# A change to a kernel

A Trainium2 kernel in Tile. Each change is traced through the code before it is run; then its result is given, and at the end why.

## The inputs

From the reference program:

~~~python
D_MODEL = 2048
BATCH = 1
SEQ = 512
DEPTH = 1
CHUNK = 64
MIX_WIDTH = D_MODEL
POOL_WIDTH = MIX_WIDTH // 2
POOL_WINDOWS = (2, 4, 8, 16)
POOL_GROUP = POOL_WIDTH // len(POOL_WINDOWS)
HGRN_WIDTH = MIX_WIDTH - POOL_WIDTH
HGRN_HEAD_DIM = 128
HGRN_HEADS = HGRN_WIDTH // HGRN_HEAD_DIM
IN_WIDTH = POOL_WIDTH + 4 * HGRN_WIDTH
D_FF = 4 * D_MODEL
EPS = 1e-6
kernel_name = "hybrid_pool_hgrn2_sandwich_block"
_drawn_inputs = setup_inputs
def setup_inputs(seed: int = 0) -> dict:
    key = jax.random.key(seed)
    ks = jax.random.split(key, 16)
    f32 = jnp.float32
    nrm = lambda k, s, sc: jax.random.normal(k, s, f32) * sc
    gain = lambda k, s: 1.0 + 0.05 * jax.random.normal(k, s, f32)
    return {
        "x": jax.random.normal(ks[0], (BATCH, SEQ, D_MODEL), f32),
        "w_in": nrm(ks[1], (DEPTH, D_MODEL, IN_WIDTH), D_MODEL ** -0.5),
        "pool_w": nrm(ks[2], (DEPTH, len(POOL_WINDOWS), POOL_GROUP, POOL_GROUP), POOL_GROUP ** -0.5),
        "pool_b": nrm(ks[3], (DEPTH, len(POOL_WINDOWS), POOL_GROUP), 0.02),
        "pool_scale": gain(ks[4], (DEPTH, POOL_WIDTH)),
        "lb_logits": nrm(ks[5], (DEPTH + 1, HGRN_WIDTH), 0.5),
        "hgrn_norm_w": gain(ks[6], (DEPTH, HGRN_WIDTH)),
        "w_out": nrm(ks[7], (DEPTH, MIX_WIDTH, D_MODEL), MIX_WIDTH ** -0.5),
        "norm_mix_pre": gain(ks[8], (DEPTH, D_MODEL)),
        "norm_mix_post": gain(ks[9], (DEPTH, D_MODEL)),
        "norm_mlp_pre": gain(ks[10], (DEPTH, D_MODEL)),
        "norm_mlp_post": gain(ks[11], (DEPTH, D_MODEL)),
        "w_mlp_in": nrm(ks[12], (DEPTH, D_MODEL, D_FF), D_MODEL ** -0.5),
        "w_mlp_out": nrm(ks[13], (DEPTH, D_FF, D_MODEL), D_FF ** -0.5),
    }
def setup_inputs(seed=0):
    import zlib
    import numpy as np
    out = dict(_drawn_inputs(seed))
    spreads = {}
    factors = {'pool_b': 5.34}
    for name, (base, spread) in spreads.items():
        noise = np.random.default_rng([zlib.crc32(name.encode()), seed]).standard_normal(out[name].shape)
        drawn = base * np.exp(spread * noise) if base else spread * noise
        out[name] = __import__('jax').numpy.asarray(drawn.astype(out[name].dtype))
    for name, factor in factors.items():
        out[name] = (out[name] * factor).astype(out[name].dtype)
    return out
~~~

## The kernel

This version passes the check below. Parts that the changes do not touch are left out, as marked.

~~~python
from contextlib import ExitStack
import concourse.bass as bass
import concourse.tile as tile
from concourse import mybir
from concourse.masks import make_identity
from concourse._compat import with_exitstack
F32 = mybir.dt.float32
F32R = mybir.dt.float32r
U32 = mybir.dt.uint32
AF = mybir.ActivationFunctionType
ALU = mybir.AluOpType
AX = mybir.AxisListType
PSUM = bass.MemoryType.PSUM
P = 128
T = 512
NT = T // P
D = 2048
DFF = 8192
HW = 1024
EPS = 1e-6
PAD = 16
LEVELS = (1, 2, 4, 8, 16, 32, 64)
# ... lines 23 to 43 left out
):
# ... lines 45 to 48 left out
    const = ctx.enter_context(tc.tile_pool(name="const", bufs=1))
    small = ctx.enter_context(tc.tile_pool(name="small", bufs=2))
    pairs = ctx.enter_context(tc.tile_pool(name="pairs", bufs=6))
    wraw = ctx.enter_context(tc.tile_pool(name="wraw", bufs=2))
    wspl = ctx.enter_context(tc.tile_pool(name="wspl", bufs=2))
    dram = ctx.enter_context(tc.tile_pool(name="dram", bufs=1, space=bass.MemoryType.DRAM))
    psg_pool = tc.tile_pool(name="psg", bufs=4, space=PSUM)
    psg = psg_pool.__enter__()
    pss_pool = tc.tile_pool(name="pss", bufs=4, space=PSUM)
    pss = pss_pool.__enter__()
    hg = tc.tile_pool(name="hg", bufs=1)
    hgp = hg.__enter__()
    late = {}
    def junk_tile(shape, name, kind=F32):
        if "tp2" in late:
            return late["tp2"].tile(shape, kind, tag="junk", bufs=1, name=name)
        return hgp.tile(shape, kind, tag="junk", bufs=2, name=name)
    x2_dram = dram.tile([T, D], F32, name="x2_dram")
    h1_dram = dram.tile([DFF // 512, 2, P, 4, 256], F32, name="h1_dram")
    mix_dram = dram.tile([2, 2, 2, P, 4, 256], F32, name="mix_dram")
    sum_dram = {(n2, i, e): dram.tile([P, 4, 512], F32, name=f"ws{n2}{i}{e}")
                for n2 in range(2) for e in range(2) for i in (5, 6, 4, 7)}
    ident = const.tile([P, P], F32, name="ident")
    make_identity(nc, ident)
    ones = const.tile([P, P], F32, name="ones")
    nc.gpsimd.memset(ones, 1.0)
    ones_r = hgp.tile([P, P], F32R, name="ones_r")
    nc.vector.tensor_copy(ones_r, ones)
    masks = {}
    for m in LEVELS[:-2]:
        nb = 64 // m
        mk = hgp.tile([P, nb, m], F32, tag="mask_all", name=f"mask{m}")
        nc.gpsimd.memset(mk, 1.0)
        nc.gpsimd.affine_select(out=mk, in_=mk, compare_op=ALU.is_ge, fill=0.0,
                                base=0, pattern=[[-2 * m, nb], [0, m]], channel_multiplier=1)
        nc.gpsimd.affine_select(out=mk, in_=mk, compare_op=ALU.is_ge, fill=0.0,
                                base=m - 1, pattern=[[2 * m, nb], [0, m]], channel_multiplier=-1)
        masks[m] = hgp.tile([P, 16 // m, m], F32, name=f"qmask{m}")
        for r in range(0, P, 32):
            nc.gpsimd.tensor_copy(masks[m][r:r + 32], mk[r:r + 32, r // (2 * m):(r + 32) // (2 * m)])
    near_id = hgp.tile([P, 32], F32, name="near_id")
    for r in range(0, P, 32):
        nc.gpsimd.tensor_copy(near_id[r:r + 32], ident[r:r + 32, r:r + 32])
    edge = {}
    for w in (2, 4, 8, 16):
        e = hgp.tile([P, w], F32, name=f"edge{w}")
        for c in range(w):
            nc.gpsimd.memset(e[:, c:c + 1], float(w) / float(c + 1))
        edge[w] = e
    voff = {"npre": 0, "mpre": 16, "hnw": 32, "pscale": 40, "lb0": 48, "lb1": 56, "pb": 64}
    vec = const.tile([P, 72], F32, name="vec")
    nc.sync.dma_start(vec, vecs)
    neg_hnw = const.tile([P, 8], F32, name="neg_hnw")
    nc.gpsimd.tensor_scalar(out=neg_hnw, in0=vec[:, 32:40], scalar1=-1.0, scalar2=None, op0=ALU.mult)
    eps_t = const.tile([P, 1], F32, name="eps_t")
    nc.vector.memset(eps_t, 4.0 * EPS)
    warm = const.tile([P, 1], F32, name="warm")
    nc.scalar.activation(out=warm, in_=ones[:, 0:1], func=AF.Sqrt)
    def vcol(nm, i):
        return vec[:, voff[nm] + i:voff[nm] + i + 1]
    def vcols(nm, n):
        return vec[:, voff[nm]:voff[nm] + n]
    def rsqrt_tiny(dst, m_ap, n):
        s = small.tile([P, n], F32, name="rs_s")
        nc.scalar.activation(out=s, in_=m_ap, func=AF.Sqrt)
        nc.vector.reciprocal(out=dst, in_=s)
        t = small.tile([P, n], F32, name="rs_t")
        nc.vector.tensor_tensor(out=t, in0=dst, in1=dst, op=ALU.mult)
        nc.vector.tensor_tensor(out=t, in0=t, in1=m_ap, op=ALU.mult)
        nc.vector.tensor_scalar(out=t, in0=t, scalar1=-0.5, scalar2=1.5, op0=ALU.mult, op1=ALU.add)
        nc.vector.tensor_tensor(out=dst, in0=dst, in1=t, op=ALU.mult)
    def mean_eps(dst, ss, n):
        nc.vector.tensor_scalar(out=dst, in0=ss, scalar1=1.0 / n, scalar2=EPS, op0=ALU.mult, op1=ALU.add)
    def row_bcast(dst, col):
# ... lines 123 to 126 left out
        else:
            parts, left = [small.tile([P, NT], F32R, name=f"rb_c{k}") for k in range(2)], ones_r
# ... lines 129 to 135 left out
        ps = pss.tile([P, T], F32, tag="s", name="rb_ps")
        for k, dg in enumerate(dgs):
            nc.tensor.matmul(ps, left, dg.rearrange("p a b -> p (a b)"), start=k == 0, stop=k == len(dgs) - 1)
        nc.scalar.copy(out=dst, in_=ps)
    class Clock:
        def __init__(self):
            self.tasks = []
        def add(self, gen, wait=0):
            self.tasks.append([wait, gen])
        def tick(self):
            for tk in list(self.tasks):
                if tk[0] > 0:
                    tk[0] -= 1
                if tk[0] == 0:
                    try:
                        tk[0] = next(tk[1])
                    except StopIteration:
                        self.tasks.remove(tk)
        def drain(self):
            while self.tasks:
                self.tick()
# ... lines 157 to 161 left out
    def w_dma(pieces=1):
        g = w_dma_gen(pieces)
        if pieces > 1:
            return g
        next(g, None)
    def w_dma_gen(pieces):
        i = wnext["dma"]
        if i >= len(wlist):
            if behind["dma"]:
                behind["dma"].pop(0)()
            return
        wnext["dma"] += 1
        ap, br, bc = wlist[i]
        raw = wraw.tile([P, 4, 512], F32, tag="raw", name=f"wr{i}")
        src = ap[br, bc]
        wtiles[i] = raw
        n = 4 // pieces
        for k in range(0, 4, n):
            nc.sync.dma_start(raw[:, k:k + n, :], src[:, k:k + n, :])
            yield
    def plain_block(n2, a, b, e):
        return w_out[2 + e if a == 1 else e, 2 * n2 + b - 1]
    def flat_block(t):
        return t.rearrange("p a b -> p (a b)")
    def sum_steps(n2):
        for i, src, plus in ((5, (1, 1), (1, 2)), (6, 5, (2, 2)), (4, 6, (2, 1)), (7, (2, 2), (1, 2))):
            for e in range(2):
                s_ = sum_dram[n2, src, e] if type(src) is int else plain_block(n2, *src, e)
                yield nc.sync.dma_start(flat_block(sum_dram[n2, i, e]), flat_block(s_), max_dma_last_dim=2048)
            for e in range(2):
                yield nc.gpsimd.dma_start(flat_block(sum_dram[n2, i, e]), flat_block(plain_block(n2, *plus, e)),
                                          accum_op=ALU.add, max_dma_last_dim=2048)
    def all_sums():
        for n2 in range(2):
            yield from sum_steps(n2)
    weight_sums = all_sums()
    def w_split_gen(pieces):
        i = wnext["split"]
        if i >= len(wlist):
            if behind["split"]:
                yield from behind["split"].pop(0)()
            return
        wnext["split"] += 1
        raw = wtiles[i]
        hi = wspl.tile([P, 4, 512], F32R, tag="hi", name=f"wh{i}")
        lo = wspl.tile([P, 4, 512], F32R, tag="lo", name=f"wl{i}")
# ... lines 208 to 216 left out
    def w_split(pieces=2):
        for _ in w_split_gen(pieces):
            pass
    def new_pair(nm):
        t = pairs.tile([P, 2, 4, 512], F32R, tag="pp", name=nm)
        return t[:, 0], t[:, 1]
    unit_no = [0]
    def take_unit():
        i = unit_no[0]
        unit_no[0] += 1
        while wnext["split"] <= i:
            w_split()
            w_dma()
        return wtiles.pop(i)
    def first_block(banks, act, w, kt):
        (ah, al), (wh, wl) = act, w
        for oi, (l, r) in enumerate(((wh, ah), (wh, al), (wl, ah))):
            for j in range(4):
                nc.tensor.matmul(banks[j], l[:, kt, j * P:(j + 1) * P], r[:, kt, :], start=oi == 0, stop=False)
# ... lines 236 to 248 left out
    def new_banks(name):
        return [psg.tile([P, 512], F32, tag="g", name=f"{name}_{j}") for j in range(4)]
# ... lines 251 to 339 left out
    NC = DFF // 512
    xT = [new_pair(f"xT{u}") for u in range(4)]
    ss_x = const.tile([P, NT, 2], F32, name="ss_x")
    rstd1 = const.tile([P, NT], F32, name="rstd1")
    rbc = const.tile([P, T], F32, name="rbc")
    xts = []
    for u in range(4):
        xt = hgp.tile([P, NT, 512], F32, tag=("Q", "K", "V", "ST")[u], name=f"xt{u}")
# ... lines 348 to 357 left out
    for k in range(2):
        xr = pairs.tile([P, 2, D], F32, tag="pp", name=f"xrow{k}")
        for t in range(2):
            x_rows.append(xr[:, t])
    def load_rows(*ts):
        for t in ts:
            nc.sync.dma_start(x_rows[t], x2d[t * P:(t + 1) * P, :])
    def keep_warm(n):
        ps = pss.tile([P, P], F32, tag="s", name="warm_ps")
        for _ in range(n):
            nc.tensor.matmul(ps, ident, ones, start=True, stop=True)
    keep_warm(10)
    def feed_x(u, kt):
        ph, pl = xT[u]
        src = xts[u][:, kt, :]
        gain = vcol("npre", u * 4 + kt)
        if (u, kt) == (0, 0):
            nc.vector.tensor_scalar(out=ph[:, kt, :], in0=src, scalar1=gain, scalar2=None, op0=ALU.mult)
        else:
            nc.scalar.activation(out=ph[:, kt, :], in_=src, func=AF.Copy, scale=gain)
        nc.vector.scalar_tensor_tensor(out=pl[:, kt, :], in0=src, scalar=gain, in1=ph[:, kt, :].bitcast(F32),
                                       op0=ALU.mult, op1=ALU.subtract)
    def norm1():
        for t in range(4):
            for h in range(2):
                half = x_rows[t][:, h * 1024:(h + 1) * 1024]
                nc.scalar.activation(out=half, in_=half, func=AF.Square, accum_out=ss_x[:, t, h:h + 1])
        ssr = small.tile([P, NT], F32, name="ssr")
        nc.vector.tensor_reduce(out=ssr, in_=ss_x, axis=AX.X, op=ALU.add)
        mean_eps(ssr, ssr, D)
        rsqrt_tiny(rstd1, ssr, NT)
        return row_bcast(rbc, rstd1)
    lbv = hgp.tile([P, 8], F32, name="lbv")
    nomlb = hgp.tile([P, 8], F32, name="nomlb")
    omlb = hgp.tile([P, 8], F32, name="omlb")
    def lower_bound_task():
        mx = small.tile([P, 8], F32, name="lb_mx")
        e0 = small.tile([P, 8], F32, name="lb_e0")
        e1 = small.tile([P, 8], F32, name="lb_e1")
# ... lines 397 to 407 left out
    MX = {}
    def mixed_room(nm):
        MX[nm] = pairs.tile([P, 2, 8, 256], F32R, tag="pp", name=f"mx{nm}")
    def mixed(i, e):
        nm, h = {(1, 0): ("12a", 0), (2, 0): ("12a", 1), (4, 0): ("4", 0), (4, 1): ("4", 1),
                 (1, 1): ("12b", 0), (2, 1): ("12b", 1)}[i, e]
        return MX[nm][:, :, 4 * h:4 * h + 4]
    def stash(c, q, k, src, scales, room=None):
        sg = (junk_tile([P, 512], "signed") if room is None else room).rearrange("p (t s) -> p t s", t=2)
        for t in range(2):
            nc.scalar.activation(out=sg[:, t], in_=src[:, t * 256:(t + 1) * 256], func=AF.Copy,
                                 scale=scales[(t + 1 + q) % 2])
        nc.scalar.dma_start(mix_dram[c, q].rearrange("t p k s -> p t k s")[:, :, k, :], sg)
    def pool_chunk(c, tags):
        st = {}
        UW = PAD + T
        def evac(j, bank):
            if j == 0:
                st["U"] = hgp.tile([P, 4, UW], F32, tag=tags[0], name=f"pu{c}")
                nc.gpsimd.memset(st["U"][:, :, 0:PAD], 0.0)
                st["pw"] = hgp.tile([P, 2, 2, 256], F32, tag="ST", name=f"pw{c}")
                nc.sync.dma_start(st["pw"], pool_w[0, 2 * c:2 * c + 2].rearrange("g (ct p) o -> p g ct o", p=P))
            if c:
                nc.vector.tensor_tensor(out=st["U"][:, j, PAD:], in0=bank, in1=rbc, op=ALU.mult)
            else:
                nc.scalar.copy(out=st["U"][:, j, PAD:], in_=bank)
        def task():
            U = st["U"]
# ... lines 436 to 439 left out
            A = hgp.tile([P, 4, UW], F32, tag=tags[1], name=f"pa{c}")
            B = hgp.tile([P, 4, UW], F32, tag=tags[2], name=f"pb{c}")
            def add(dst, src, sh, lo, sl):
                nc.vector.tensor_tensor(out=dst[:, sl, lo:], in0=src[:, sl, lo:], in1=src[:, sl, lo - sh:UW - sh],
                                        op=ALU.add)
            def diff(g, w, s):
                sl = slice(2 * g, 2 * g + 2)
                nc.vector.tensor_tensor(out=s[:, sl, PAD:PAD + w], in0=s[:, sl, PAD:PAD + w],
                                        in1=edge[w].unsqueeze(1).to_broadcast([P, 2, w]), op=ALU.mult)
                nc.vector.scalar_tensor_tensor(out=s[:, sl, PAD:], in0=s[:, sl, PAD:], scalar=1.0 / w,
                                               in1=U[:, sl, PAD:], op0=ALU.mult, op1=ALU.subtract)
            lo2, hi2 = slice(0, 2), slice(2, 4)
            pw = hgp.tile([P, 2, 2, 2, 256], F32R, tag="K", name=f"ps{c}")
# ... lines 453 to 457 left out
            def split(g, sl, s):
                nc.scalar.copy(out=dh, in_=s[:, sl, PAD:])
                nc.vector.tensor_tensor(out=dl, in0=s[:, sl, PAD:], in1=dh.bitcast(F32), op=ALU.subtract)
            def maps(g):
                for o in range(2):
                    ps = pss.tile([P, 512], F32, tag="s", name="pps")
                    for ct in range(2):
                        wh, wl = (pw[:, k, g, ct, o * P:(o + 1) * P] for k in range(2))
                        nc.tensor.matmul(ps, wh, dh[:, ct], start=ct == 0, stop=False)
                        nc.tensor.matmul(ps, wh, dl[:, ct], start=False, stop=False)
                        nc.tensor.matmul(ps, wl, dh[:, ct], start=False, stop=ct == 1)
                    j = 2 * g + o
                    y = U[:, j, PAD:]
                    nc.vector.tensor_scalar(out=y, in0=ps, scalar1=vcol("pb", 4 * c + j),
                                            scalar2=vcol("pscale", 4 * c + j), op0=ALU.add, op1=ALU.mult)
                    if c == 0:
# ... lines 474 to 508 left out
    class Hgrn:
        def __init__(self, c):
            self.c = c
        def evac_f(self, j, bank):
            if j == 0:
                self.F = hgp.tile([P, 4, T], F32, tag="F", name=f"F{self.c}")
            nc.vector.tensor_tensor(out=self.F[:, j, :], in0=bank, in1=rbc, op=ALU.mult)
        def gates(self):
            self.K = hgp.tile([P, 4, T], F32, tag="K", name=f"K{self.c}")
# ... lines 518 to 528 left out
        def evac_q(self, j, bank):
            if j == 0:
                self.Q = hgp.tile([P, 4, T], F32, tag="Q", name=f"Q{self.c}")
            nc.vector.tensor_tensor(out=self.Q[:, j, :], in0=bank, in1=rbc, op=ALU.mult)
            if j == 0:
                clock.add(chain(self.scores, self.states), 2)
        def evac_v(self, t, bank):
            if t == 0:
                self.V = hgp.tile([P, NT, 512], F32, tag="V", name=f"V{self.c}")
            nc.scalar.activation(out=self.V[:, t, :], in_=bank, func=AF.Copy, scale=rstd1[:, t:t + 1])
        def evac_g(self, t, bank):
            if t == 0:
                self.G = hgp.tile([P, NT, 512], F32, tag="K", name=f"G{self.c}")
            nc.scalar.activation(out=self.G[:, t, :], in_=bank, func=AF.Sigmoid, scale=rstd1[:, t:t + 1])
        def scores(self):
            F, Q, K = self.F, self.Q, self.K
            self.ST = hgp.tile([P, 4, NT, P], F32, tag="ST", name=f"ST{self.c}")
            self.near = hgp.tile([P, 4, NT, 32], F32, tag="near", name=f"near{self.c}")
            pr = hgp.tile([P, 4, T], F32, tag="V", name=f"pr{self.c}")
            def near_sums(pr, n):
                ps = pss.tile([P, 4, NT, n], F32, tag="s", name="cps")
                for h in range(4):
                    src = pr[:, h].rearrange("p (w r x) -> p r w x", w=NT, r=4)
                    for r in range(4):
                        rs = slice(32 * r, 32 * r + 32)
                        nc.tensor.matmul(ps[rs, h], ones[:, 0:32], src[:, r], start=True, stop=True)
                return ps.rearrange("p h w x -> p (h w) x")
            for hp in range(2):
                hs = slice(2 * hp, 2 * hp + 2)
# ... lines 558 to 567 left out
            self.merge_near(1, next1.unsqueeze(3))
            nc.gpsimd.memset(self.ST, 0.0)
            self.decay(1, slice(0, 4))
            yield 2
# ... lines 572 to 576 left out
        def level(self, m):
            Q, K = self.Q, self.K
# ... lines 579 to 582 left out
            for h in range(4):
                if h % nh == 0:
                    tiles.append(pss.tile([P, nh, NT, nb, i], F32, tag="s", name="lps"))
# ... lines 586 to 596 left out
            if m <= 16:
                self.merge_near(m, tiles[0].rearrange("p h w b i -> p (h w) b i"))
                return
            for k, ps in enumerate(tiles):
                dst = self.ST[:, nh * k:nh * k + nh].rearrange("p h w t -> p (h w) t")
                src = ps.rearrange("p h w b i -> p (h w) (b i)")
                for r in range(0, P, 2 * m):
                    rs = slice(r, r + m)
                    nc.scalar.copy(out=dst[rs, :, r + m:r + 2 * m], in_=src[rs])
        def merge_near(self, m, src):
            dst = self.near.rearrange("p h w (b two i) -> p (h w) b two i", two=2, i=m)
            nc.vector.copy_predicated(dst[:, :, :, 1, :],
                                      masks[m].bitcast(U32).unsqueeze(1).to_broadcast([P, 16, 16 // m, m]), src)
        def place_near(self):
            for r in range(0, P, 32):
                rs = slice(r, r + 32)
                nc.gpsimd.tensor_copy(self.ST[rs, :, :, rs].rearrange("p h w t -> p (h w) t"),
                                      self.near[rs].rearrange("p h w t -> p (h w) t"))
        def decay(self, m, hs):
            NB = (hs.stop - hs.start) * T // (2 * m)
            Qv, Kv, Fv = (x[:, hs].rearrange("p h (b two i) -> p (h b) two i", two=2, i=m)
                          for x in (self.Q, self.K, self.F))
            nc.vector.tensor_tensor(out=Qv[:, :, 1, :], in0=Qv[:, :, 1, :],
                                    in1=Fv[:, :, 0, m - 1:m].to_broadcast([P, NB, m]), op=ALU.mult)
            nc.vector.tensor_tensor(out=Kv[:, :, 0, :], in0=Kv[:, :, 0, :],
                                    in1=Fv[:, :, 1, m - 1:m].to_broadcast([P, NB, m]), op=ALU.mult)
            nc.vector.tensor_tensor(out=Fv[:, :, 1, m - 1:m], in0=Fv[:, :, 1, m - 1:m],
                                    in1=Fv[:, :, 0, m - 1:m], op=ALU.mult)
        def states(self):
            self.S = []
            kts = {}
            for h in range(5):
                if h < 4:
                    tp = pss.tile([P, NT, P], F32, tag="s", name="ktps")
                    for w in range(3):
                        nc.tensor.transpose(out=tp[:, w, :], in_=self.K[:, h, w * P:(w + 1) * P], identity=ident)
                    kts[h] = hgp.tile([P, 3, P], F32, tag="KT", bufs=2, name="kt")
                    nc.scalar.copy(out=kts[h], in_=tp[:, 0:3, :])
                if h:
                    g = h - 1
                    kv = pss.tile([P, NT, P], F32, tag="s", name="kvps")
# ... lines 638 to 640 left out
                    S = hgp.tile([P, 3, P], F32, tag=f"S{g}", name=f"S{self.c}_{g}")
# ... lines 642 to 648 left out
        def outputs(self):
            c = self.c
            ssh = small.tile([P, 4, NT], F32, name="ssh")
            for h in range(4):
                hs = slice(h * P, (h + 1) * P)
                po = pss.tile([P, NT, P], F32, tag="s", name="po")
# ... lines 655 to 665 left out
            rh = small.tile([P, 4, NT], F32, name="rh")
# ... lines 667 to 674 left out
            for h in range(4):
                ps = pss.tile([P, 512], F32, tag="s", name="ops")
                for w in range(NT):
                    nc.tensor.transpose(out=ps[:, w * P:(w + 1) * P], in_=self.G[:, w, h * P:(h + 1) * P],
                                        identity=ident)
                g = vcol("hnw", 4 * c + h)
                if c == 0:
                    a = mixed(1, 0)
                    nc.scalar.activation(out=a[:, 0, h], in_=ps[:, 0:256], func=AF.Copy, scale=g)
                    nc.vector.scalar_tensor_tensor(out=a[:, 1, h], in0=ps[:, 0:256], scalar=g,
                                                   in1=a[:, 0, h].bitcast(F32), op0=ALU.mult, op1=ALU.subtract)
                neg_g = neg_hnw[:, 4 * c + h:4 * c + h + 1]
                if c == 0:
                    stash(c, 0, h, ps, (g, neg_g), self.Q[:, h, :])
                else:
                    for i, scale, ts in ((6, neg_g, slice(0, 256)), (7, g, slice(256, 512))):
                        nc.scalar.activation(out=SR[1][:, TERM[i], h], in_=ps[:, ts], func=AF.Copy, scale=scale)
                yield 1
    hgr = [Hgrn(0), Hgrn(1)]
    pe0, pt0 = pool_chunk(0, ("F", "Q", "V"))
    pe1, pt1 = pool_chunk(1, ("F", "Q", "V"))
    evacs = {U0: pe0, U1: pe1}
    for c in range(2):
        evacs[(F0, F1)[c]] = hgr[c].evac_f
        evacs[(Q0, Q1)[c]] = hgr[c].evac_q
        evacs[(V0, V1)[c]] = hgr[c].evac_v
        evacs[(G0, G1)[c]] = hgr[c].evac_g
    def chain(*gens):
        for g in gens:
            yield from g()
    first = {}
    ss_m = const.tile([P, NT, 4], F32, name="ss_m")
    X, YZ, HI, LO, A = {}, {}, {}, {}, {}
    late["Y"], ring = [], []
    def late_pools():
        clock.drain()
        hg.__exit__(None, None, None)
        yp = ctx.enter_context(tc.tile_pool(name="yp", bufs=2))
        tp2 = ctx.enter_context(tc.tile_pool(name="tp2", bufs=3))
        late["tp2"], late["yp"] = tp2, yp
        late["Y"].append(yp.tile([P, NT, 1024], F32, tag="Y", name="YR"))
        ring.append(yp.tile([P, 2, 2, 4, 256], F32R, tag="Y", name="ring1"))
        YZ[0] = tp2.tile([P, 4, 512], F32, tag="big", bufs=1, name="YZ0")
        late["wpost"] = [tp2.tile([P, 1024], F32, tag="tmp", bufs=4, name=f"wpost{h}") for h in range(2)]
    def load_wpost(h):
        nc.sync.dma_start(late["wpost"][h], norm_mix_post[0:1, h * 1024:(h + 1) * 1024].broadcast_to([P, 1024]))
    def yrow(t, c0, c1):
        k = c0 // 1024
        return late["Y"][k][:, t, c0 - 1024 * k:c1 - 1024 * k]
    def half_root(y, m, ss):
        nc.scalar.activation(out=y, in_=ss, func=AF.Sqrt, scale=4.0 / D, bias=eps_t)
        nc.vector.tensor_scalar(out=m, in0=ss, scalar1=-4.0 / D, scalar2=-4.0 * EPS, op0=ALU.mult, op1=ALU.add)
        nc.vector.reciprocal(out=y, in_=y)
    def row_rstd(t):
        ss = small.tile([P, 1], F32, name="sst")
        m = small.tile([P, 1], F32, name="msq")
        y = small.tile([P, 1], F32, name="rt_y")
        r = small.tile([P, 1], F32, name="rt")
        nc.vector.tensor_reduce(out=ss, in_=ss_m[:, t, :], axis=AX.X, op=ALU.add)
        half_root(y, m, ss)
        nc.vector.scalar_tensor_tensor(out=r, in0=y, scalar=m, in1=y, op0=ALU.mult, op1=ALU.mult)
        nc.vector.scalar_tensor_tensor(out=r, in0=r, scalar=3.0, in1=y, op0=ALU.add, op1=ALU.mult)
        return r
    ss2 = const.tile([P, NT, 2], F32, name="ss2")
    rstd2 = const.tile([P, NT], F32, name="rstd2")
    def rows_rstd(t0):
        ss = small.tile([P, 2], F32, name="sst2")
        m = small.tile([P, 2], F32, name="msq2")
        y = small.tile([P, 2], F32, name="rt_y2")
        r = small.tile([P, 2], F32, name="rt2")
        nc.vector.tensor_reduce(out=ss, in_=ss_m[:, t0:t0 + 2, :], axis=AX.X, op=ALU.add)
        half_root(y, m, ss)
        nc.vector.tensor_tensor(out=r, in0=y, in1=y, op=ALU.mult)
        nc.vector.tensor_tensor(out=r, in0=r, in1=m, op=ALU.mult)
        nc.vector.scalar_tensor_tensor(out=r, in0=r, scalar=3.0, in1=y, op0=ALU.add, op1=ALU.mult)
        return [r[:, k:k + 1] for k in range(2)]
    def load_xr(i):
        xr = pairs.tile([P, 2, D], F32, tag="pp", name=f"xr{i}")
        for k in range(2):
            t = 2 * i + k
            nc.sync.dma_start(xr[:, k], x2d[t * P:(t + 1) * P, :])
            late["xr", t] = xr[:, k]
    def residual(t, us=range(4)):
        for u in us:
            cs = slice(u * 512, (u + 1) * 512)
            yv = yrow(t, cs.start, cs.stop)
            nc.vector.scalar_tensor_tensor(out=yv, in0=yv, scalar=late["rt", t // 2 * 2][t % 2],
                                           in1=late["xr", t][:, cs], op0=ALU.mult, op1=ALU.add)
    def keep_x2(t, hs=(0, 1)):
        n_out = (2, 2, 1, 0)[t]
        for h in hs:
            dst = out2d if h >= 2 - n_out else x2_dram
            nc.sync.dma_start(dst[t * P:(t + 1) * P, h * 1024:(h + 1) * 1024], late["Y"][h][:, t])
    def norm2_task():
        for group in (((0, 1), (0, 0)), ((1, 1), (1, 0)), ((2, 1), (3, 1)), ((2, 0),), ((3, 0),)):
            for t, h in group:
                yv = late["Y"][h][:, t]
                nc.scalar.activation(out=yv, in_=yv, func=AF.Square, accum_out=ss2[:, t, h:h + 1])
            yield 1
        ssr = small.tile([P, NT], F32, name="ssr")
        nc.vector.tensor_reduce(out=ssr, in_=ss2, axis=AX.X, op=ALU.add)
        mean_eps(ssr, ssr, D)
        rsqrt_tiny(rstd2, ssr, NT)
        yield from row_bcast(rbc, rstd2)
        late["rbc2"] = True
    NP = DFF // 1024
    ORDER = (1, 2, 5, 3, 6, 7, 4)
    order = [(0, 1), (0, 2), (1, 2)] + [(0, i) for i in ORDER[2:]] + [(1, i) for i in ORDER if i != 2]
    order += [(g, i) for g in range(2, 2 * NP) for i in ORDER]
    slots = [(g, i, q) for g, i in order for q in range(2)]
# ... lines 785 to 790 left out
    def w_block(g, a, b, q):
        if g < NP:
            return w_mlp_in[2 * (a - 1) + q, 2 * g + b - 1]
        return w_mlp_out[2 * (g - NP) + a - 1, 2 * q + b - 1]
    def load_x(x):
        if x < 4 * NP:
            nc.sync.dma_start(X[x % 3], w_block(x // 2, 1, 1, x % 2))
    def load_yz(n):
        if n < len(yz_blocks):
            nc.sync.dma_start(YZ[n % 2], w_block(*yz_blocks[n]))
    def split_gen(k):
# ... lines 802 to 814 left out
        if more:
            def add():
                nc.gpsimd.dma_start(raw, w_block(g, *more, q), accum_op=ALU.add)
            if k == 1:
                held.append(add)
# ... lines 820 to 825 left out
    held = []
    def w_split_all(k):
        for _ in split_gen(k):
            pass
    def begin_x(x):
        X[x] = wraw.tile([P, 4, 512], F32, tag="raw", name=f"X{x}")
        load_x(x)
    def new_act(i, pool=None, tag="pp"):
        A[i] = (pool or pairs).tile([P, 2, 8, 256], F32R, tag=tag, name=f"a{i}")
    def split_in(i, q, src, neg=False):
        a = A[i][:, :, 4 * q:4 * q + 4]
        if neg:
            nc.scalar.activation(out=a[:, 0], in_=src, func=AF.Copy, scale=-1.0)
            nc.vector.scalar_tensor_tensor(out=a[:, 1], in0=src, scalar=-1.0, in1=a[:, 0].bitcast(F32),
                                           op0=ALU.mult, op1=ALU.subtract)
        else:
            nc.scalar.copy(out=a[:, 0], in_=src)
            nc.vector.tensor_tensor(out=a[:, 1], in0=src, in1=a[:, 0].bitcast(F32), op=ALU.subtract)
    def to_sum(dst, src, op):
        nc.vector.tensor_tensor(out=dst, in0=dst, in1=src, op=op)
    RM = {}
    def raw_in(tp, kh, q):
        if (tp, kh) == (2, 2):
            if q not in RM:
                RM[q] = tp2.tile([P, 4, 256], F32, tag="tmp", bufs=4, name=f"A22{q}")
            return RM[q]
        return RM[tp, kh][:, 4 * q:4 * q + 4]
    def feed_in(tp, u, engine):
        dst = raw_in(tp, 1 + u // 2, u % 2)
        for k2 in range(2):
            ps = pss.tile([P, 2, 256], F32, tag="s", name="fps")
            for k in range(2):
                c = u * 512 + (2 * k2 + k) * P
                for t in range(2):
                    nc.tensor.transpose(out=ps[:, k, t * P:(t + 1) * P],
                                        in_=yrow(2 * tp - 2 + t, c, c + P), identity=ident)
            g0 = u * 4 + 2 * k2
            if engine == "act":
                for k in range(2):
                    nc.scalar.activation(out=dst[:, 2 * k2 + k], in_=ps[:, k], func=AF.Copy,
                                         scale=vcol("mpre", g0 + k))
            else:
                gain = vec[:, voff["mpre"] + g0:voff["mpre"] + g0 + 2].unsqueeze(2).to_broadcast([P, 2, 256])
                nc.vector.tensor_tensor(out=dst[:, 2 * k2:2 * k2 + 2], in0=ps, in1=gain, op=ALU.mult)
    SR = {}
    def load_terms(e, *terms):
        for i in terms:
            nc.sync.dma_start(SR[e][:, TERM[i]], mix_dram[e, *{7: (0, 1), 5: (1, 1), 6: (0, 0), 3: (1, 0)}[i]])
    TERM = {7: 0, 5: 1, 6: 2, 3: 3}
    def new_terms(e):
        SR[e] = pairs.tile([P, 4, 4, 256], F32, tag="pp", name=f"terms{e}")
    def add_term(e, i, j):
        nc.vector.tensor_tensor(out=SR[e][:, TERM[i]], in0=SR[e][:, TERM[i]], in1=SR[e][:, TERM[j]], op=ALU.add)
    def split_into(a, src, neg=False):
        if neg:
            nc.scalar.activation(out=a[:, 0], in_=src, func=AF.Copy, scale=-1.0)
            nc.vector.scalar_tensor_tensor(out=a[:, 1], in0=src, scalar=-1.0, in1=a[:, 0].bitcast(F32),
                                           op0=ALU.mult, op1=ALU.subtract)
        else:
            nc.scalar.copy(out=a[:, 0], in_=src)
            nc.vector.tensor_tensor(out=a[:, 1], in0=src, in1=a[:, 0].bitcast(F32), op=ALU.subtract)
    def split_plain(i):
        split_into(mixed(i, 1), SR[1][:, TERM[{1: 6, 2: 3, 4: 5}[i]]], i != 2)
    S, sums_made = {}, [0]
    def split_sum(n2, i, e):
        k = sums_made[0] % 2
        sums_made[0] += 1
        S[n2, i, e] = ring[-1][:, k]
        split_into(S[n2, i, e], SR[e][:, TERM[i]], i == 7)
    def first_sums():
        new_terms(0)
        load_terms(0, 7, 5, 6, 3)
        yield 3
        for i, j in ((5, 7), (7, 6), (6, 5), (3, 6)):
            add_term(0, i, j)
            yield 1
        ring.append(pairs.tile([P, 2, 2, 4, 256], F32R, tag="pp", name="ring0"))
        for i in (5, 3):
            split_sum(0, i, 0)
            yield 1
    first["sums"] = first_sums
    mslots = [(0, i, e) for e in range(2) for i in ORDER]
    mslots += [(1, i, e) for i in ORDER for e in range(2)]
    n_mix = len(mslots)
    def load_mix(m):
        n2, i, e = mslots[m]
        src = plain_block(n2, *{1: (1, 1), 2: (2, 1), 3: (2, 2)}[i], e) if i < 4 else sum_dram[n2, i, e]
        nc.sync.dma_start(MW[(m + 1) % 3], src)
    def mix_split_gen(m):
# ... lines 915 to 932 left out
    MW = {}
    def begin_mix(q):
        MW[1 - q] = X[1 - q] = wraw.tile([P, 4, 512], F32, tag="raw", name=f"X{1 - q}")
        if q == 0:
            MW[2] = hgp.tile([P, 4, 512], F32, tag="F", name="MZ")
            load_mix(0)
            load_mix(1)
        else:
            load_mix(2)
    behind["dma"] = [lambda: begin_mix(0), lambda: begin_mix(1)]
    def first_mix_split():
        HI[0] = wspl.tile([P, 4, 512], F32R, tag="hi", name="mh0")
        LO[0] = wspl.tile([P, 4, 512], F32R, tag="lo", name="ml0")
        return mix_split_gen(0)
# ... lines 947 to 961 left out
    HI[1] = wspl.tile([P, 4, 512], F32R, tag="hi", name="mh1")
    LO[1] = wspl.tile([P, 4, 512], F32R, tag="lo", name="ml1")
    oa, og = ([psg.tile([P, 512], F32, tag="g", name=f"o{nm}{h}") for h in range(2)] for nm in "ag")
    def products_mix(m, hook):
        n2, i, e = mslots[m]
        bank = oa if i in (1, 6, 7, 4) else og
        hi, lo = HI[m % 2], LO[m % 2]
        a = S[n2, i, e] if i in (5, 3, 6, 7) else mixed(i, e)
        begins, ends_ = i in (1, 2, 5) and (n2 == 0 or e == 0), n2 == 0 or e == 1
        for h in range(2):
            for kt in range(4):
# ... lines 973 to 977 left out
    def evac_half(m, h):
        n2, i, e = mslots[m]
        if n2 and e == 0:
            return
        bank = (oa if i in (1, 6, 7, 4) else og)[h]
        tp, b = {1: (1, 1), 2: (1, 1), 5: (2, 2), 3: (1, 2), 6: (1, 2), 7: (2, 2), 4: (2, 1)}[i]
        t, n = 2 * tp - 2 + h, 2 * n2 + b - 1
        yv = yrow(t, n * 512, (n + 1) * 512)
        second = n2 == 0 and e == 1
        src = bank
        if i in (1, 5, 3, 4) and not second:
            if m == 3:
                nc.vector.tensor_copy(yv, bank)
                return
            if i != 4 or n2 == 0:
                nc.scalar.copy(out=yv, in_=bank)
                return
        else:
            nc.vector.tensor_tensor(out=yv, in0=yv, in1=bank, op=ALU.subtract if i in (6, 7) else ALU.add)
            src = yv
        if (n2, e) == (0, 0) or (second and i not in (2, 6, 7, 4)):
            return
        def square_of():
            junk = junk_tile([P, 512], "junk")
            nc.scalar.activation(out=junk, in_=src, func=AF.Square, accum_out=ss_m[:, t, n:n + 1])
        if h == 0 or m == n_mix - 1:
            square_of()
        else:
            squares.append(square_of)
        wp = late["wpost"][n2][:, (b - 1) * 512:b * 512]
        def weigh():
            nc.vector.tensor_tensor(out=yv, in0=src, in1=wp, op=ALU.mult)
        if n2 and i == 4:
            weighs.insert(h, weigh)
        else:
            weighs.append(weigh)
    weighs, squares = [], []
    def run_weighs(most=8):
        for _ in range(min(most, len(weighs))):
            weighs.pop(0)()
    def yx_room():
        yx = pairs.tile([P, 2, 2048], F32, tag="pp", name="YX")
        X[2], YZ[1] = (yx[:, h].rearrange("p (a b) -> p a b", a=4) for h in range(2))
        RM[1, 1] = yx[:, 0].rearrange("p (a b) -> p a b", a=8)
        load_yz(1)
    def ru_room():
        ru = pairs.tile([P, 2, 8, 256], F32, tag="pp", name="RU")
        RM[2, 1], RM[1, 2] = ru[:, 0], ru[:, 1]
    def rstd_of(t0):
        late["rt", t0] = rows_rstd(t0)
    def begin_mixing():
        late["Y"].append(pairs.tile([P, NT, 1024], F32, tag="pp", name="YL"))
        new_terms(1)
        load_terms(1, 5, 3)
    def second_rooms():
        late_pools()
        MW[2] = YZ[0]
        load_mix(10)
        load_wpost(0)
    def second_terms():
        mixed_room("12b")
        split_plain(2)
        split_plain(1)
    def sum_step(*args):
        return lambda: split_sum(*args)
    def add_step(*args):
        return lambda: add_term(1, *args)
    def add_by_dma(i, j):
        nc.gpsimd.dma_start(SR[1][:, TERM[i]], SR[1][:, TERM[j]], accum_op=ALU.add)
    mplan = {
        0: ([begin_mixing], []),
        3: ([sum_step(0, 6, 0)], []),
        4: ([sum_step(0, 7, 0)], []),
        5: ([], [lambda: split_plain(4), lambda: add_by_dma(5, 7), lambda: add_by_dma(7, 6)]),
        6: ([second_terms, second_rooms], []),
        7: ([add_step(6, 5)], []),
        8: ([sum_step(0, 5, 1)], [add_step(3, 6)]),
        9: ([sum_step(0, 3, 1), lambda: load_wpost(1)], []),
        10: ([sum_step(0, 6, 1)], []),
        11: ([sum_step(0, 7, 1)], []),
        14: ([sum_step(1, 5, 0)], []),
        15: ([sum_step(1, 5, 1)], []),
        19: ([sum_step(1, 3, 0)], []),
        20: ([lambda: load_xr(0), sum_step(1, 3, 1)], []),
        21: ([sum_step(1, 6, 0)], []),
        22: ([sum_step(1, 6, 1)], []),
        23: ([sum_step(1, 7, 0)], []),
        24: ([sum_step(1, 7, 1), run_weighs, yx_room], []),
        25: ([lambda: load_xr(1), lambda: rstd_of(0)], [lambda: residual(0, (0, 1)), lambda: residual(1, (0, 1))]),
        26: ([lambda: new_act(1)], [lambda: residual(0, (2, 3)), lambda: residual(1, (2, 3)), ru_room]),
        27: ([lambda: feed_in(1, 0, "act"), lambda: split_first(0), lambda: split_first(1)],
             [lambda: feed_in(1, 1, "act"), lambda: split_in(1, 1, raw_in(1, 1, 1)), lambda: keep_x2(0),
              lambda: keep_x2(1)]),
    }
    def split_first(k2):
        ks = slice(2 * k2, 2 * k2 + 2)
        src, a = raw_in(1, 1, 0)[:, ks], A[1][:, :, ks]
        nc.scalar.copy(out=a[:, 0], in_=src)
        nc.vector.tensor_tensor(out=a[:, 1], in0=src, in1=a[:, 0].bitcast(F32), op=ALU.subtract)
    for m in range(n_mix):
        before, amid = mplan.get(m, ([], []))
        def mhook(h):
            if m < n_mix - 1:
                evac_half(m, h)
            if h == 0:
                for f in amid:
                    f()
            if m == n_mix - 1:
                evac_half(m, h)
            for _ in range((2 - 2 * h) if m in (3, 4) else 1):
                clock.tick()
# ... lines 1089 to 1099 left out
    PA, PG = og, oa
    def spl(i, q, tp, kh, neg=False):
        return lambda: split_in(i, q, raw_in(tp, kh, q), neg)
    def acc(dst, src, op, q):
        return lambda: to_sum(raw_in(*dst, q), raw_in(*src, q), op)
    def s7(q):
        return acc((1, 1), (2, 1), ALU.subtract, q)
    def s1(q):
        return acc((2, 1), (2, 2), ALU.subtract, q)
    def s2(q):
        return lambda: nc.vector.tensor_tensor(out=raw_in(2, 1, q), in0=raw_in(2, 2, q), in1=raw_in(1, 1, q),
                                               op=ALU.add)
    def s3(q):
        return acc((1, 2), (2, 1), ALU.subtract, q)
    def feed_step(tp, u, engine):
        return lambda: feed_in(tp, u, engine)
    tmp = {}
    def new_tmp(i):
        tmp[i] = tp2.tile([P, 4, 256], F32, tag="tmp", bufs=4, name=f"t{i}")
    def new_pm():
        PM.extend(pss.tile([P, 512], F32, tag="s", name=f"pm{h}") for h in range(2))
    def keep_pm():
        new_tmp("next")
        for h in range(2):
            nc.scalar.copy(out=tmp["next"][:, 2 * h:2 * h + 2], in_=PM[h].rearrange("p (a b) -> p a b", a=2))
    PM = []
    plan = {
        0: ([], [run_weighs, lambda: rstd_of(2), feed_step(1, 2, "act"), feed_step(1, 3, "dve")]),
        1: ([lambda: new_act(2), spl(2, 0, 1, 2)], [lambda: residual(2)]),
        2: ([spl(2, 1, 1, 2)], [lambda: residual(3), lambda: held.pop(0)(), lambda: clock.add(norm2_task(), 2)]),
        3: ([], [feed_step(2, 0, "act"), feed_step(2, 1, "act")]),
        4: ([feed_step(2, 2, "act"), feed_step(2, 3, "act"), s7(0), s1(0), new_pm],
# ... lines 1132 to 1175 left out
    def finish_in(i, tp, c):
        t = tmp[i]
        rb = rbc[:, (tp - 1) * 256:tp * 256].unsqueeze(1).to_broadcast([P, 4, 256])
        nc.vector.scalar_tensor_tensor(out=t, in0=t, scalar=0.0, in1=rb, op0=ALU.max, op1=ALU.mult)
        yield
        nc.scalar.activation(out=t, in_=t, func=AF.Square)
        nc.gpsimd.dma_start(h1_dram[c, tp - 1], t)
    def run_ends():
        for e in list(ends):
            if next(e, "end") == "end":
                ends.remove(e)
# ... lines 1187 to 1191 left out
        def half(banks, s_):
            if s_ is None:
                return banks[h].rearrange("p (a b) -> p a b", a=2)
            return banks[h][:, :, s_ * 256:(s_ + 1) * 256]
        def add(j, banks, sign=ALU.add, parts=(0, 1)):
            t = tmp[j][:, 2 * h:2 * h + 2]
            for s_ in (parts if wide else (None,)):
                nc.vector.tensor_tensor(out=t, in0=t, in1=half(banks, s_), op=sign)
        def take(j, banks):
            nc.scalar.copy(out=tmp[j][:, 2 * h:2 * h + 2], in_=half(banks, 0 if wide else None))
            if wide:
                add(j, banks, parts=(1,))
# ... lines 1204 to 1239 left out
    M = {}
    n_in = 14 * NP
    last_in = n_in - 14
    def begin_out(d):
        if d == 1:
            M["r"] = pairs.tile([P, 2, 2, 4, 256], F32, tag="pp", name="r")
            load_r(0)
        elif d == 3:
            M["12"] = pairs.tile([P, 2, 2, 4, 256], F32R, tag="pp", name="o12")
            AO[1], AO[2] = M["12"][:, 0], M["12"][:, 1]
        elif d == 5:
            t = pairs.tile([P, 2, 2, 4, 256], F32R, tag="pp", name="o53")
            AO[5], AO[3] = t[:, 0], t[:, 1]
        elif d == 7:
            M["y1"] = yp.tile([P, 2, D], F32, tag="Y", name="YT1")
        elif d == 9:
            M["y2"] = pairs.tile([P, 2, D], F32, tag="pp", name="YT2")
        elif d == 11:
            t = pairs.tile([P, 2, 2, 4, 256], F32R, tag="pp", name="o67")
            AO[6], AO[7] = t[:, 0], t[:, 1]
        elif d == 13:
            t = yp.tile([P, 2, 2, 4, 256], F32R, tag="Y", name="o4")
            AO[4] = t[:, 0]
    AO = {}
    def load_r(p):
        if p < NP:
            for h in range(2):
                nc.sync.dma_start(M["r"][:, h].rearrange("p a j t -> p a (j t)"),
                                  h1_dram[2 * p + h].rearrange("a p j t -> p a (j t)"))
    def r_block(tp, kh):
        return M["r"][:, kh - 1, tp - 1]
    def split_a(i, src):
        a = AO[i]
        nc.scalar.copy(out=a[:, 0], in_=src)
        nc.vector.tensor_tensor(out=a[:, 1], in0=src, in1=a[:, 0].bitcast(F32), op=ALU.subtract)
    SO = {}
    def sum_a(dst, a, b, op):
        if dst not in SO:
            SO[dst] = tp2.tile([P, 4, 256], F32, tag="tmp", bufs=4, name=f"S{dst}")
        nc.vector.tensor_tensor(out=SO[dst], in0=a if a is not None else SO[1 - dst],
                                in1=b if b is not None else SO[1 - dst], op=op)
# ... lines 1281 to 1299 left out
    def run_pend(k, most=2):
        for _ in range(most):
            if pend and pend[0][3] <= k:
                p, i, f, _at = pend.pop(0)
                f()
                if i:
                    ready.add((p, i))
    for k in range(n_in):
        g = slots[k][0]
        before, amid = plan.get(k, ([], []))
        def hook(n):
            if n == 0:
                if "rbc2" in late:
                    run_ends()
            if n == 1:
                evac_in(k, 0)
                for f in amid:
                    f()
# ... lines 1318 to 1329 left out
        if k == n_first - 1:
# ... lines 1331 to 1333 left out
            psm_pool = tc.tile_pool(name="psm", bufs=1, space=PSUM, reuse_waits="tile")
            psm = psm_pool.__enter__()
            ps_in = [psm.tile([P, 2, 512], F32, name=f"ps{q}") for q in range(4)]
            PA, PG = ps_in[2:4], ps_in[0:2]
    psm_pool.__exit__(None, None, None)
    pso_pool = tc.tile_pool(name="pso", bufs=1, space=PSUM, reuse_waits="tile")
    pso = pso_pool.__enter__()
    al = [pso.tile([P, 2, 512], F32, name=f"al{q}") for q in range(2)]
    ga = [pso.tile([P, 2, 512], F32, name=f"ga{q}") for q in range(2)]
    def products(k, hk=None):
        g, i, q = slots[k]
        bank = (al if i in (1, 6, 7, 4) else ga)[q]
        a, hi, lo = AO[i], HI[k % 2], LO[k % 2]
        for h, kt in hk or [(h, kt) for kt in range(4) for h in range(2)]:
            ts = slice(h * P, (h + 1) * P)
            for oi, (l, r) in enumerate(((0, hi), (0, lo), (1, hi))):
                nc.tensor.matmul(bank[h] if type(bank) is list else bank[:, h, :], a[:, l, kt, ts], r[:, kt, :],
                                 start=i in (1, 2, 5) and kt == 0 and oi == 0,
                                 stop=kt == 3 and oi == 2, skip_group_check=True)
    TARGET = {1: (1, 1, 1), 2: (1, 1, 1), 5: (2, 2, 1), 3: (1, 2, 1), 6: (1, 2, -1), 7: (2, 2, -1), 4: (2, 1, 1)}
    FIRST, LAST = (1, 5, 3, 4), (2, 6, 7, 4)
    def y_rows(t):
        return M["y1" if t < 2 else "y2"][:, t % 2]
# ... lines 1357 to 1372 left out
            def rest():
                for h in range(2):
                    square(2 * tp - 2 + h, n)
                wp = M["wpost"][:, cs].unsqueeze(1).to_broadcast([P, 2, 512])
                nc.vector.tensor_tensor(out=yv, in0=yv, in1=wp, op=ALU.mult)
            later.append(rest)
    def square(t, n):
        junk = junk_tile([P, 512], "junk")
        nc.scalar.activation(out=junk, in_=y_rows(t)[:, n * 512:(n + 1) * 512], func=AF.Square,
                             accum_out=ss_m[:, t, n:n + 1])
    def run_later():
        for f in later:
            f()
        later.clear()
    later = []
    def add_scaled(t, c0, src, factor):
        y = y_rows(t)[:, c0:c0 + 1024]
        for part, at in src:
            nc.scalar.activation(out=y[:, at], in_=part, func=AF.Copy, scale=factor)
        nc.gpsimd.dma_start(out2d[t * P:(t + 1) * P, c0:c0 + 1024], y, accum_op=ALU.add)
    def tail(k):
        rt = {}
        def cols(n):
            return slice(n * 512, (n + 1) * 512)
        def src(t, n):
            return M["yw", n][:, t % 2] if n in (0, 2) else y_rows(t)[:, cols(n)]
        def add_bank(t, n):
            y = y_rows(t)[:, cols(n)]
            nc.vector.tensor_tensor(out=y, in0=y, in1=al[n // 2][t % 2], op=ALU.add)
        def weigh(t, n):
            nc.vector.tensor_tensor(out=M["yw", n][:, t % 2], in0=y_rows(t)[:, cols(n)], in1=M["wpost"][:, cols(n)],
                                    op=ALU.mult)
        def whole(t, n):
            nc.vector.scalar_tensor_tensor(out=y_rows(t)[:, cols(n)], in0=src(t, n), scalar=rt[t],
                                           in1=M["xs", t][:, cols(n)], op0=ALU.mult, op1=ALU.add)
        def store(t, n0, n1, queue):
            cs = slice(n0 * 512, n1 * 512)
            queue.dma_start(out2d[t * P:(t + 1) * P, cs], y_rows(t)[:, cs])
        def rows_of(h, kts):
            return [(h, kt) for kt in kts]
        products(k, rows_of(0, range(4)))
        products(k, rows_of(1, (0, 1)))
        w_split_all(k + 1)
        steps.pop(0)()
        steps.pop(0)()
        evac_out(k - 1)
        add_bank(2, 0)
# ... lines 1420 to 1447 left out
    def load_xs(t, tl):
        M["xs", t] = tl
        w = D if t == 3 else D // 2
        nc.sync.dma_start(tl[:, 0:w], x2_dram[t * P:(t + 1) * P, 0:w])
    def flat(tl):
        return tl.rearrange("p a b c -> p (a b c)")
    base = len(slots) - 14
    steps = []
    for k in range(n_in, len(slots) - 2):
        g, i, q = slots[k]
        assert (g - NP, i) in ready
        if k == base:
            pso_pool.__exit__(None, None, None)
            pso = ctx.enter_context(tc.tile_pool(name="psl", bufs=1, space=PSUM, reuse_waits="tile"))
            al = [[pso.tile([P, 512], F32, name=f"la{q}{h}") for h in range(2)] for q in range(2)]
            ga = [pso.tile([P, 2, 512], F32, name=f"lg{q}") for q in range(2)]
# ... lines 1464 to 1474 left out
        elif d == 4:
# ... lines 1476 to 1478 left out
            for n in (0, 2):
                M["yw", n] = tp2.tile([P, 2, 512], F32, tag="tmp", bufs=4, name=f"yw{n}")
        if d == 10:
            factors = rows_rstd(0)
            for t in range(2):
                for c0 in (0, 1024):
                    steps.append(lambda t=t, c0=c0: add_scaled(
                        t, c0, ((y_rows(t)[:, c0:c0 + 1024], slice(0, 1024)),), factors[t]))
            steps.pop(0)()
        elif d == 11:
            steps.pop(0)()
            break
        evac_out(k)
    tail(len(slots) - 2)
_INS = ['x', 'w_in', 'pool_w', 'pool_b', 'pool_scale', 'lb_logits', 'hgrn_norm_w', 'w_out',
        'norm_mix_pre', 'norm_mix_post', 'norm_mlp_pre', 'norm_mlp_post', 'w_mlp_in', 'w_mlp_out']
def kernel(**inputs):
# ... lines 1496 to 1500 left out
    for name in _INS:
# ... lines 1502 to 1507 left out
        args.append(nc.dram_tensor(f"in_{name}", a.shape, mybir.dt.from_np(a.dtype), kind="ExternalInput").ap())
# ... lines 1509 to 1511 left out
    for name, a in (("x_t", x_t), ("vecs", np.ascontiguousarray(np.concatenate(cols).T))):
        arrays[f"in_{name}"] = a
        args.append(nc.dram_tensor(f"in_{name}", a.shape, mybir.dt.from_np(a.dtype), kind="ExternalInput").ap())
    args.append(nc.dram_tensor("out_0", (1, T, D), F32, kind="ExternalOutput").ap())
# ... lines 1516 to 1520 left out
~~~

## The check

Each version is built for the chip and then run in the instruction-level simulator with its race detector on. The run must end, and the outputs must be finite and agree with the reference within bounds. A version can fail by a data race, a semaphore race, a deadlock, NaN or inf, wrong values, a read of memory that it has not written, or a refusal by the build. The simulator fills memory that was never written with NaN and refuses most reads of bytes that still belong to an earlier tile. Tile gives a tile its slot at its first write; tiles of one tag take their slots in the order in which the code first writes them, while other ready work may be reordered; a deadlock over slots is found when the kernel is built. The race detector takes semaphore waits and drains, with what follows from them, as order. Queue order serves between TensorE's matmuls and transposes, except in the row-tile case below; on another engine it does not order a compute instruction's write after an earlier compute instruction's read, whatever the distance. It also counts as data races, when nothing orders them, two engines on one PSUM bank and 32-partition quadrant, reads included; two matmuls from different row tiles of one tiling mode into one bank and quadrant; and two Pool instructions in which different Q7 cores both read or both write the same 16 partitions, the cores being counted from each operand's start partition. A wait on an engine's compute instruction covers its earlier compute instructions. Most reads of SBUF or PSUM bytes last written under another tensor's name are refused, padding included.

## Change 1, to the kernel above

~~~diff
--- before.py
+++ after.py
@@ -689,6 +689,9 @@
                 else:
                     for i, scale, ts in ((6, neg_g, slice(0, 256)), (7, g, slice(256, 512))):
                         nc.scalar.activation(out=SR[1][:, TERM[i], h], in_=ps[:, ts], func=AF.Copy, scale=scale)
+                    SR["early"] = self.Q[:, :, 0:256]
+                    nc.vector.scalar_tensor_tensor(out=self.Q[:, h, 0:256], in0=ps[:, 256:512], scalar=g,
+                                                   in1=SR[1][:, TERM[5], h], op0=ALU.mult, op1=ALU.add)
                 yield 1
     hgr = [Hgrn(0), Hgrn(1)]
     pe0, pt0 = pool_chunk(0, ("F", "Q", "V"))
@@ -891,7 +894,8 @@
         k = sums_made[0] % 2
         sums_made[0] += 1
         S[n2, i, e] = ring[-1][:, k]
-        split_into(S[n2, i, e], SR[e][:, TERM[i]], i == 7)
+        src = SR["early"] if (n2, i, e) == (0, 5, 1) else SR[e][:, TERM[i]]
+        split_into(S[n2, i, e], src, i == 7)
     def first_sums():
         new_terms(0)
         load_terms(0, 7, 5, 6, 3)
@@ -1036,22 +1040,27 @@
         load_wpost(0)
     def second_terms():
         mixed_room("12b")
+        split_plain(1)
         split_plain(2)
-        split_plain(1)
+        add_early()
     def sum_step(*args):
         return lambda: split_sum(*args)
     def add_step(*args):
         return lambda: add_term(1, *args)
-    def add_by_dma(i, j):
-        nc.gpsimd.dma_start(SR[1][:, TERM[i]], SR[1][:, TERM[j]], accum_op=ALU.add)
+    def add_early():
+        t = SR[1][:, TERM[6]]
+        nc.vector.tensor_tensor(out=t, in0=t, in1=SR.pop("early"), op=ALU.add)
+    def keep_early():
+        nc.gpsimd.dma_start(SR[1][:, TERM[5]], SR["early"])
+    def seventh_sum():
+        nc.gpsimd.dma_start(SR[1][:, TERM[7]], SR[1][:, TERM[6]], accum_op=ALU.add)
     mplan = {
         0: ([begin_mixing], []),
         3: ([sum_step(0, 6, 0)], []),
         4: ([sum_step(0, 7, 0)], []),
-        5: ([], [lambda: split_plain(4), lambda: add_by_dma(5, 7), lambda: add_by_dma(7, 6)]),
+        5: ([seventh_sum], [lambda: split_plain(4), keep_early, sum_step(0, 5, 1)]),
         6: ([second_terms, second_rooms], []),
-        7: ([add_step(6, 5)], []),
-        8: ([sum_step(0, 5, 1)], [add_step(3, 6)]),
+        7: ([add_step(3, 6)], []),
         9: ([sum_step(0, 3, 1), lambda: load_wpost(1)], []),
         10: ([sum_step(0, 6, 1)], []),
         11: ([sum_step(0, 7, 1)], []),
~~~

### Trace

1. The diff, hunk by hunk.
 - `outputs`, c = 1: `SR["early"]` names a view of `self.Q` (hgp, tag "Q"), and a VectorE op writes `self.Q[:, h, 0:256]` from `ps[:, 256:512]`, `g` and `SR[1][:, TERM[5], h]`.
 - `split_sum`: for (0, 5, 1) the source becomes `SR["early"]`. The destination stays `ring[-1][:, k]`.
 - `second_terms`: the plain splits swap order, and `add_early` is added (T6 += early).
 - `add_by_dma` goes. `keep_early` copies early to T5 by a Pool-queue DMA, and `seventh_sum` does T7 += T6 by an accumulating DMA.
 - `mplan`: m = 5 gets `seventh_sum` before, and `keep_early` and `sum_step(0, 5, 1)` amid. Entry 7 becomes `add_step(3, 6)`, and entry 8, with the split of (0, 5, 1), is gone.

2. Values. Before the change: T5 += T7, T7 += T6, T6 += T5, T3 += T6. After it, early = g·ps[256:512] + T5, and the existing activation writes T7 = g·ps[256:512], so early is the old new-T5. `seventh_sum` at m = 5 uses T6 before `add_early` at m = 6. `split_plain(4)` reads the original T5, traced ahead of `keep_early`, which overwrites it. `split_plain(1)` reads T6 ahead of `add_early`. T3 += T6 comes at m = 7, after `split_plain(2)` read T3 at m = 6. The algebra is the same on every term.

3. Operands of the new VectorE op: one PSUM input (`ps`), one SBUF input (T5), a [P, 1] scalar `g` and an SBUF output. Only one tensor input is in PSUM, within the limit the Trainium skill gives in "PSUM — Partial Sum Buffer". T5 is loaded by `load_terms(1, 5, 3)` in `begin_mixing` at m = 0, straight after `new_terms(1)`. The same `outputs` code needs `SR[1]` for T6 and T7, so it too runs after `begin_mixing`. Legal and written.

4. Is `self.Q` still wanted by head h when it is overwritten? Part of `outputs` is left out (lines 655 to 665). The printed shape is a loop over h making `po`, then a second loop over h holding the new write. For c = 0 the same second loop already reuses `self.Q[:, h, :]` as room for `stash`, which overwrites it, so Q is dead there. The generator is the same for both c. Closed by `stash(c, 0, h, ps, (g, neg_g), self.Q[:, h, :])`.

5. Does the view outlive its pool? `late_pools` runs `hg.__exit__` from `second_rooms`, the second entry at m = 6. Readers of early are `keep_early` and `split_sum` (m = 5) and `add_early` (in `second_terms`, first entry at m = 6). All are traced ahead of the exit, and `SR.pop("early")` leaves no later use.

6. Is early complete at m = 5? `mhook` runs amid before its own ticks, so the m = 5 amid comes after the ticks of m = 0 to 4, where m = 3 and 4 give two at h = 0 and none at h = 1. The old `add_by_dma(5, 7)` stood in the same amid list and read all four heads of T7, which come from the same loop body and the same yield. `seventh_sum` sits in before of m = 5, with no tick between. The new write precedes the yield of its head, so four heads of T7 mean four heads of early.

7. Which ring half does the moved split take? `sums_made` counts: (0, 5, 0) → 0 and (0, 3, 0) → 1 in `first_sums`; m = 3, (0, 6, 0) → 0; m = 4, (0, 7, 0) → 1; m = 5, (0, 5, 1) → 0. The parity of the next calls is unchanged: (0, 3, 1) → 1 at m = 9, (0, 6, 1) → 0 at m = 10. But `ring[-1]` differs. `ring1` is appended in `late_pools`, called at m = 6. At m = 8 the old call got `ring1` in yp. At m = 5 the list holds only `ring0`, a `pairs` tile with tag "pp". So S[0, 5, 1] is now `ring0[:, 0]`.
 Does that overwrite a live half? `ring0[:, 0]` held S[0, 6, 0], read by products of m = 4, already traced. No value is lost.

8. How long does `ring0` live now? `mslots` entries 0 to 6 are (0, i, 0) for i = 1, 2, 5, 3, 6, 7, 4, and 7 to 13 are (0, i, 1). So (0, 5, 1) is m = 9. Before the change the last read of `ring0` was S[0, 7, 0] at m = 5. Now it is the matmuls of m = 9.

9. Who wants its slot? `pairs` has `bufs=6`, and every tile here has tag "pp". Around m = 6:
 - MX "12a": `mixed(1, 0)` is read again at m = 14, (1, 1, 0).
 - MX "4": (4, 1) is read at m = 13 and m = 27.
 - `terms0`: `split_sum(1, 5, 0)` reads it at m = 14 and (1, 7, 0) at m = 23.
 - `ring0`: now until m = 9.
 - `YL`: written by evacuations from the early slots on, read by `residual` from m = 25.
 - `terms1`: read to `sum_step(1, 7, 1)` at m = 24.
 That is six. The calls making "12a" and "4" are in left-out lines, but `MX[nm]` is filled by `mixed_room`, which uses `pairs`, and `mixed` needs both.
 The seventh is MX "12b", made by `mixed_room("12b")` in `second_terms` at m = 6 and first written by `split_plain(1)`. In the passing code `ring0` was the one tile released in time, after m = 5, which fits.

10. Can "12b" wait until m = 9? Products of m = 7, (0, 1, 1), take `a = mixed(1, 1)`, which is "12b" half 0. So the matmuls of m = 7 need the "12b" write, that needs a slot, and the earliest slot to be freed is that of `ring0`, after the matmuls of m = 9.
 Could the scheduler run the matmuls of m = 9 first? They read `HI[m % 2]`, which is `HI[1]`, the single tile `mh1`, also read at m = 7. The split that fills `HI[1]` for m = 9 must follow the m = 7 matmuls that read m = 7's weights there. So m = 9 waits for m = 7, m = 7 for "12b", and "12b" for m = 9. The cycle is closed by printed lines.

11. Could another of the six be freed first? "12a", "4", `terms0`, `YL` and `terms1` are all read at m = 13 or later, each after m = 7 on the same accumulation path. None helps.

12. Remaining places. `keep_early` is a plain float32 copy between SBUF tiles, and the accumulating DMA stays on the Pool queue, which the Trainium skill requires in "DMA: Bandwidth & Descriptors". `seventh_sum` follows the activations that write T6 and T7 through Tile's tracking. No further fault appears.

13. Weighing. The arithmetic and operands hold, but moving `sum_step(0, 5, 1)` ahead of `late_pools` keeps `ring0` alive to m = 9 while "12b" needs its slot at m = 6. This does not depend on timing, and slot deadlocks are found at build, ahead of any run. The forecast is a deadlock over the "pp" slots. The remaining doubt is the unprinted allocation of "12a" and "4".

Verdict before the run: it deadlocks (chance of passing: 6 in 100).

### Result

The version deadlocked.

~~~text
DeadlockException: Deadlock detected!
Tile mx12b_4206 (needed by I-4207, InstActivation from kernel.py::884) is waiting for a slot of tag 'pp' of pool 'pairs' (bufs=6); all of that tag's slots are held by YL_3912, mx12a_655, mx4_604, ring0_3834, terms0_3727, terms1_3913.
If the tiles on a line above must be live at the same time, raise bufs= for their tag or give some of them another tag.
  line 1525, in kernel: with tile.TileContext(nc) as tc:
~~~

## Trying a fix

Steps 7 to 10 found this: mx12b_4206 is the tile of `mixed_room("12b")`, and ring0_3834 is the only one of the six holders that could be freed in time. `sum_step(0, 5, 1)` in entry 5 fills it, and the matmuls of m = 9 read it.

~~~diff
--- before.py
+++ after.py
@@ -895,6 +895,5 @@
         sums_made[0] += 1
         S[n2, i, e] = ring[-1][:, k]
-        src = SR["early"] if (n2, i, e) == (0, 5, 1) else SR[e][:, TERM[i]]
-        split_into(S[n2, i, e], src, i == 7)
+        split_into(S[n2, i, e], SR[e][:, TERM[i]], i == 7)
     def first_sums():
         new_terms(0)
@@ -1059,7 +1058,8 @@
         3: ([sum_step(0, 6, 0)], []),
         4: ([sum_step(0, 7, 0)], []),
-        5: ([seventh_sum], [lambda: split_plain(4), keep_early, sum_step(0, 5, 1)]),
+        5: ([seventh_sum], [lambda: split_plain(4), keep_early]),
         6: ([second_terms, second_rooms], []),
         7: ([add_step(3, 6)], []),
+        8: ([sum_step(0, 5, 1)], []),
         9: ([sum_step(0, 3, 1), lambda: load_wpost(1)], []),
         10: ([sum_step(0, 6, 1)], []),
~~~

At m = 8 `ring[-1]` is `ring1`, as in the passing kernel, so `ring0` is last read at m = 5 and frees the slot for "12b". The split reads T5, which `keep_early` has filled, because the view of `self.Q` has left its pool. The count stays 4, so half 0 is taken and all parities hold. No tile is added. The remaining risk is a second fault around the new write into `self.Q`, behind left-out lines. Chance of passing: 88 in 100.

The patched version passed the check.

The run confirms that the deadlock goes when the split of (0, 5, 1) stands at m = 8 and takes `SR[e][:, TERM[i]]`; the patched version was not run on a chip. The patch cures the fault for the check. It gives up the split at m = 5, straight from `SR["early"]`; that split now needs the copy by `keep_early`. No run tested either hunk alone.

## Why change 1 failed

The rule that decides the case comes from the check's description: a tile gets its slot at its first write, so that write waits until a slot is free. It is a deadlock when every release waits, in turn, for that write; here `bufs=6` leaves no slot for a seventh live tile, and the last read of `ring0` waits for "12b".

Before the change the split of (0, 5, 1) stood at m = 8, after `late_pools` had appended `ring1`, so it wrote to the yp tile and `ring0` ended with slot (0, 7, 0) at m = 5.

One more tie supports step 10: slot m = 8, (0, 2, 1), also multiplies "12b" and accumulates in the banks `og` that m = 9 uses.

Moving the split back needs a new source too, since `SR.pop("early")` runs at m = 6.

On a chip. The build stops while the instructions are being ordered, so no program exists and nothing reaches a chip.

The trace in hindsight. Steps 7 to 10 decided it, and their counts hold: `sums_made` gives k = 0 for the moved split, and slot 9 is (0, 5, 1). Step 10 says too much with "closed by printed lines": the split that refills `HI[1]` is in the left-out part of `mix_split_gen`.

Step 4 rested on left-out lines of `outputs`, and step 9 on the unprinted making of "12a" and "4"; the message settles the doubt of step 9. It does not name the link from m = 9 back to m = 7. The patched version keeps the early sum, `keep_early` and `seventh_sum`, and it passed, so the check found no second fault in them.

To carry over. When a write through a "latest buffer" name such as `ring[-1]` is moved earlier, check which tile that name holds at the new place, how far that tile's last read moves, and whether that last read itself waits for a later tile of the same tag that needs the slot.
